# A change to a kernel

A Trainium2 kernel in raw Bass. Each change is traced through the code before it is run; then its result is given, and at the end why.

## The inputs

From the reference program:

~~~python
D_MODEL = 1024
BATCH = 1
SEQ = 512
DEPTH = 2
HEAD_DIM = 64
N_Q_HEADS = 8
N_KV_HEADS = 2
GQA_GROUP = N_Q_HEADS // N_KV_HEADS
WINDOW = 128
ROPE_THETA = 10000.0
RET_HEADS = 4
RET_QK_DIM = 128
RET_V_DIM = 2 * RET_QK_DIM
RET_CHUNK = 128
RET_THETA = 10000.0
D_FF = 4 * D_MODEL
EPS = 1e-6
ATT_Q = N_Q_HEADS * HEAD_DIM
ATT_KV = N_KV_HEADS * HEAD_DIM
RET_QK = RET_HEADS * RET_QK_DIM
RET_V = RET_HEADS * RET_V_DIM
SPLIT_SIZES = (ATT_Q, ATT_KV, ATT_KV, RET_QK, RET_QK, RET_V, RET_V, D_MODEL, D_MODEL)
W_IN = sum(SPLIT_SIZES)
SPLIT_POINTS = tuple(int(v) for v in np.cumsum(SPLIT_SIZES)[:-1])
GRID_W = 64
CTX_LEN = 256
D_MIX = D_MODEL
D_MLSTM = D_MIX // 2
D_NA = D_MIX - D_MLSTM
H_MLSTM = D_MLSTM // HEAD_DIM
H_NA = D_NA // HEAD_DIM
N_GATE = 4 * H_MLSTM
D_IN = 4 * D_MLSTM + 3 * D_NA + N_GATE
MLSTM_CHUNK = 64
NA_ROWS_MAX = 8
NA_COLS = 16
D_FF_2 = 4 * D_MODEL
N_MOD = 6
ROPE_BASE = 10000.0
F_BIAS_LO = 3.0
F_BIAS_HI = 6.0
_drawn_inputs = setup_inputs
def setup_inputs(seed=0):
    out = dict(first_inputs(seed))
    for name, value in second_inputs(seed + 1).items():
        if name != "x":
            out[name + "_2"] = value
    return out
def setup_inputs(seed=0):
    import zlib
    import numpy as np
    out = dict(_drawn_inputs(seed))
    spreads = {}
    factors = {'sinks': 6.938,
     'norm1_g_2': 5.777,
     'mlstm_norm_g_2': 8.0,
     'rpb_2': 8.0,
     'norm2_g_2': 4.381,
     'final_g_2': 2.844}
    for name, (base, spread) in spreads.items():
        noise = np.random.default_rng([zlib.crc32(name.encode()), seed]).standard_normal(out[name].shape)
        drawn = base * np.exp(spread * noise) if base else spread * noise
        out[name] = jnp.asarray(drawn.astype(out[name].dtype))
    for name, factor in factors.items():
        out[name] = (out[name] * factor).astype(out[name].dtype)
    return out
~~~

## The kernel

This version passes the check below. Parts that the changes do not touch are left out, as marked.

~~~python
P = 128
D_MODEL, SEQ, DEPTH = 1024, 512, 2
KT = D_MODEL // P
HALF_KT = KT // 2
TT = SEQ // P
D_FF = 4 * D_MODEL
QUARTERS = D_FF // D_MODEL
EPS = 1e-6
HEAD = 64
WINDOW = 128
ATT_HEADS, ATT_GROUPS = 8, 2
ATT_Q, ATT_KV = 512, 128
RET_HEADS, RET_QK, RET_V = 4, 128, 256
CTX = 256
ALL = CTX + SEQ
# ... lines 16 to 21 stand in the diff
MASKED = -1e30
IN_1 = 48
# ... lines 24 to 50 left out
    at = np.cumsum([0, ATT_Q, ATT_KV, ATT_KV, RET_HEADS * RET_QK, RET_HEADS * RET_QK,
                    RET_HEADS * RET_V, RET_HEADS * RET_V, D_MODEL])
# ... lines 53 to 65 left out
        rows = np.concatenate(pair)
# ... lines 67 to 121 left out
def hybrid_then_dit(nc, dram, out):
# ... lines 123 to 125 left out
    F, R = mybir.dt.float32, mybir.dt.float32r
    ALU, ACT, AX = mybir.AluOpType, mybir.ActivationFunctionType, mybir.AxisListType
    ds = bass.ds
    KB = 1024
    BASE = 16512
    def sb(name, at, shape, dt=F):
        return nc.alloc_sbuf_tensor_at(name, [P, *shape], dt, offset=BASE + int(at))
# ... lines 133 to 138 left out
    CONST = 112 * KB
    c0 = sb("c0", CONST, [3 * P])
    ident, ones, swap_half = c0[:, 0:P], c0[:, P:2 * P], c0[:, 2 * P:3 * P]
# ... lines 142 to 151 left out
    SMALL = VECS + 4 * N_VEC + 24
# ... lines 153 to 158 left out
    tiny = sb("tiny", SMALL + 1088, [2, 16])
    DYN = 135 * KB
# ... lines 161 to 198 left out
    causal = [c2[:, 2 * SEQ:2 * SEQ + P], c2[:, 2 * SEQ + P:2 * SEQ + 2 * P]]
    col_mask = c2[:, 2 * SEQ + 2 * P:C2]
    GATE = CONST + 1536 + 4 * C2
# ... lines 202 to 215 left out
    qn = sb("qn", DYN, [4, ALL])
    kn = sb("kn", DYN + 12 * KB, [4, ALL])
    yn_hi = sb("yn_hi", DYN, [4, ALL], R)
    yn_lo = sb("yn_lo", DYN + 12 * KB, [4, ALL], R)
    vn = sb("vn", DYN + 24 * KB, [ST, H2 * HEAD])
# ... lines 221 to 229 stand in the diff
    qm = sb("qm", 0, [4, ALL])
    km = sb("km", 12 * KB, [4, ALL])
    om = sb("om", OM, [4, ALL])
    hs = sb("hs", DYN + 24 * KB, [ST, H2, HEAD])
# ... lines 234 to 250 left out
    with ctx:
        ps = ctx.enter_context(nc.psum_tensor("ps", [P, 8, SEQ], F))
# ... lines 253 to 260 left out
        bank_read = [sem(f"bank_read{j}") for j in range(RING)]
# ... lines 262 to 283 left out
        units = [(n, g, i) for n in range(TT) for g in range(ATT_GROUPS) for i in range(2)]
        cx_loaded, c2_loaded, xf_done, spilled, reloaded = sem("cx_loaded"), sem("c2_loaded"), sem("xf_done"), sem("spilled"), sem("reloaded")
        mod_ready, gain_ready = sem("mod_ready"), sem("gain_ready")
        z_ready, zrot_ready, ztok_ready, rope_part, rope_2 = sem("z_ready"), sem("zrot_ready"), sem("ztok_ready"), sem("rope_part"), sem("rope_2")
        om_half = sem("om_half")
        bias_loaded = [sem(f"bias_loaded{j}") for j in range(2)]
        bias_ready = sem("bias_ready")
        ns_ready, nsx_done, nsc_done, nmx_done, nneg_ready = sem("ns_ready"), sem("nsx_done"), sem("nsc_done"), sem("nmx_done"), sem("nneg_ready")
        nexp_done, nrec_done, np_ready, npt_ready = sem("nexp_done"), sem("nrec_done"), sem("np_ready"), sem("npt_ready")
        npt_copied, npv_ready, nhi_ready, nlo_ready = sem("npt_copied"), sem("npv_ready"), sem("nhi_ready"), sem("nlo_ready")
# ... lines 294 to 300 left out
        G_VN, G_GATE, G_QM, G_VM, G_OM, G_OUT2, G_UP = 2, 3, 4, 6, 7, 8, 10
        START_2 = DEPTH * G1
# ... lines 303 to 322 stand in the diff
            return list(range(t, CT)) if t < CT else list(range(CT)) + list(range(t, ST))
        def gw_layout(first):
            at, runs, where = 0, [[] for _ in range(ST)], {}
# ... lines 326 to 363 left out
        def _(pe):
# ... lines 365 to 433 left out
                def scores(u):
                    n, g, i = units[u]
                    rows = slice(g * HEAD, (g + 1) * HEAD)
                    keys = slice(max(n - 1, 0) * P, (n + 1) * P)
                    wide = keys.stop - keys.start
                    for e in range(2):
                        last = nc.tensor.matmul(ps[:, 4 + u % 2, e * 2 * P:e * 2 * P + wide], aq[rows, 2 * i + e, n * P:(n + 1) * P],
                                                ak[rows, keys], start=True, stop=True)
                    last.then_inc(sc_ready, 1)
                def weighted(u):
                    n, g, i = units[u]
                    pe.wait_ge(pt_copied, l * N_ATT + (u + 1))
                    if u >= 1:
                        pe.wait_ge(olo_ready, l * N_ATT + u)
                    first = 0 if n else 1
                    for b in range(first, 2):
                        last = nc.tensor.matmul(ps[g * HEAD:(g + 1) * HEAD, 7, 0:2 * P],
                                                av[:, n - 1 + b, g * HEAD:(g + 1) * HEAD], pt_sb[:, u % 2, b, :, :],
                                                start=(b == first), stop=(b == 1))
                    last.then_inc(pv_ready, 1)
# ... lines 454 to 584 left out
            def chunk_2(g, j, hi, lo, need_ctx=True, pads=0, norm=None):
                arrive(g, j, pads)
                for k in range(KT):
                    if norm is not None:
                        pe.wait_ge(hlo_ready, norm * KT + k + 1)
                    last = blocks_2(j, k, hi(k), lo(k), need_ctx)
                last.then_inc(chunk_used, 1 + pads)
            def normed(g, j, need_ctx=True, pads=0, norm=None):
                chunk_2(g, j, lambda k: c_hi[:, k, :], lambda k: c_lo[:, k, :], need_ctx, pads, norm)
            def to_tokens(j, n, x_bank, c_bank):
                pe.wait_ge(z_ready, n + 1)
                for t in range(ST):
                    bank = ps[:, c_bank, t * P:(t + 1) * P] if t < CT else ps[:, x_bank, (t - CT) * P:(t - CT + 1) * P]
# ... lines 598 to 639 stand in the diff
                    if a == 0:
                        pe.wait_ge(lo_ready, g * RING + j + 1)
# ... lines 642 to 655 stand in the diff
                        pe.wait_ge(z_ready, nz + c + 1)
                        nc.tensor.matmul(ps[:, c % 2, :], swap_half, zm[:, c % 2, X], start=True, stop=True).then_inc(zrot_ready, 1)
# ... lines 658 to 684 stand in the diff
                runs, where = gw_layout(first)
                pe.wait_ge(gate_a, L * 3 + 3)
                for t in range(ST):
                    bank = ps[:, 0, t * P:(t + 1) * P] if t < TT else ps[:, 1, (t - TT) * P:(t - TT + 1) * P]
# ... lines 689 to 691 left out
                def scores(h):
                    rows = slice(h % 2 * HEAD, h % 2 * HEAD + HEAD)
                    for s in range(ST):
                        n = h * ST + s
                        b = 2 * (n % 2)
                        t0 = max(first, CT if s >= CT else 0)
                        if s == 0 and h >= 2 and h % 2 == 0:
                            pe.wait_ge(head_done, L * H2 + h - 1)
                        if n >= 2:
                            pe.wait_ge(mg_ready, L * N_UNITS + (n - 1))
                        key = km[rows, h // 2, s * P:(s + 1) * P]
                        nc.tensor.matmul(ps[:, b, t0 * P:SEQ], key, qm[rows, h // 2, t0 * P:SEQ], start=True, stop=True)
                        nc.tensor.matmul(ps[:, b + 1, 0:ALL - SEQ], key, qm[rows, h // 2, SEQ:ALL],
                                         start=True, stop=True).then_inc(ms_ready, 1)
# ... lines 706 to 741 left out
                for f in range(4):
                    for t in range(first, ST):
                        bank = ps[:, 2 * f + 1, t * P:(t + 1) * P] if t < CT else ps[:, 2 * f, (t - CT) * P:(t - CT + 1) * P]
# ... lines 745 to 747 left out
            for L in range(DEPTH):
                need_ctx = L + 1 < DEPTH
                first = 0 if need_ctx else CT
                g0 = START_2 + L * G2
# ... lines 752 to 761 stand in the diff
                        to_tokens(j - 1, nz + j - 1, j - 1, 4 + j - 1)
                to_tokens(3, nz + 3, 3, 7)
                normed(g0 + G_GATE, 0, pads=3)
                for j in range(RING):
# ... lines 766 to 772 stand in the diff
                pe.wait_ge(ylo_ready, L * 4 + 4)
                y_hi = lambda k: ym_hi[:, k, :] if k < 4 else yn_hi[:, k - 4, :]
                y_lo = lambda k: ym_lo[:, k, :] if k < 4 else yn_lo[:, k - 4, :]
                with pe.Fori(0, 2) as i:
# ... lines 777 to 793 left out
        def _(act):
# ... lines 795 to 847 left out
                def take(c):
                    g, j = g0 + (G_RET + c // RING), c % RING
                    act.wait_ge(chunk_used, g * RING + (j + 1))
                    if c >= 2:
                        act.wait_ge(bank_read[(j + 2) % RING], g + (3 if j >= 2 else 2))
                    nc.scalar.activation(stage[:, c % 2, :], ps[:, j, :], ACT.Copy).then_inc(rz_ready, 1)
                    split(g, j)
# ... lines 855 to 946 left out
            def square_2(k, first, read=None):
# ... lines 948 to 951 left out
                nc.scalar.activation(squares_2[k][:, X], x[:, k, :], ACT.Square).then_inc(sq_ready, 1)
            def norm_2(n, first, m, L, col):
                act.wait_ge(sq_used, n + 1)
                nc.scalar.activation(rms[:, 0, first:ST], ps[:, 4, first:ST], ACT.Sqrt, bias=eps[:, 0:1], scale=1.0 / D_MODEL).then_inc(std_ready, 1)
                if m is None:
                    return
                for k in range(KT):
                    act.wait_ge(hf_ready, m * KT + (k + 1))
                    at = L * ADA + col + k
                    if first == 0:
                        nc.scalar.activation(c_hi[:, k, C], hf_2[:, k % 2, C], ACT.Identity, bias=mod[:, 1, at:at + 1])
                    nc.scalar.activation(c_hi[:, k, X], hf_2[:, k % 2, X], ACT.Identity, bias=mod[:, 0, at:at + 1]).then_inc(hhi_ready, 1)
# ... lines 964 to 1032 stand in the diff
                f = slice(64, P)
                act.wait_ge(gate_v, L * 9 + 2)
                nc.scalar.activation(cum_f[f, :], cum_f[f, :], ACT.Exp).then_inc(gate_a, 1)
                act.wait_ge(gate_a, L * 3 + 1)
                nc.scalar.activation(cum_f[f, :], cum_f[f, :], ACT.Ln, bias=ones[f, 0:1]).then_inc(gate_a, 1)
            def gate_rows_end(L):
# ... lines 1039 to 1041 left out
                nc.scalar.activation(key_w[64:P, :], key_w[64:P, :], ACT.Exp, scale=-1.0).then_inc(gate_a, 1)
            def mlstm(L, first):
                runs, where = gw_layout(first)
                last_row = first * P
                def load_maxima(h):
                    act.dma_start(m_row[:, h % 2, :, :], m_spill[:, h, :].rearrange("d (o t) -> o d t", o=1).broadcast_to([P, 2, ALL])).then_inc(m_loaded[h % 2], 16)
# ... lines 1048 to 1096 left out
            act.dma_start(cx[:, :, :], dram["ctx"]).then_inc(cx_loaded, 16)
            act.wait_ge(ada_used, DEPTH * (ADA // 3) + 1)
# ... lines 1099 to 1102 left out
            for L in range(DEPTH):
# ... lines 1104 to 1106 left out
                norm_2(FIRST_MOD + 1 + 2 * L, 0, FIRST_MOD + 2 * L, L, 0)
                act.wait_ge(hlo_ready, (FIRST_MOD + 2 * L + 1) * KT)
                act.dma_start(x_spill, x[:, :, :]).then_inc(spilled, 16)
                act.dma_start(cx_spill, cx[:, :, :]).then_inc(spilled, 16)
# ... lines 1111 to 1123 stand in the diff
                    split(g0 + G_GATE, j)
                neighborhood(L, need_ctx, g0)
                gate_rows(L)
                gate_rows_end(L)
# ... lines 1128 to 1134 stand in the diff
                for k in range(KT):
                    split(g0 + G_OUT2 + k // RING, k % RING)
# ... lines 1137 to 1140 left out
                lo = first * P
# ... lines 1142 to 1166 left out
        def _(dve):
# ... lines 1168 to 1185 left out
                def lower(k):
                    dve.wait_ge(hhi_ready, n * KT + (k + 1))
                    nc.vector.tensor_tensor(h_lo[:, k, :], tmp[:, k % 2, :], h_hi[:, k, :].bitcast(F), ALU.subtract).then_inc(hlo_ready, 1)
# ... lines 1189 to 1226 left out
                def normalised(u):
                    wide = 2 * P if units[u][0] else P
                    c = tiny[:, u % 2, :]
                    dve.wait_ge(exp_done, l * N_ATT + (u + 1))
                    nc.vector.tensor_tensor(c[:, 8:10], c[:, 4:6], c[:, 6:8], ALU.add).then_inc(den_done, 1)
                    dve.wait_ge(den_done, l * (2 * N_ATT) + (2 * u + 1))
                    nc.vector.reciprocal(c[:, 10:12], c[:, 8:10]).then_inc(den_done, 1)
                    dve.wait_ge(den_done, l * (2 * N_ATT) + (2 * u + 2))
                    for e in range(2):
                        last = nc.vector.tensor_scalar(p_sb[:, u % 2, e, 0:wide], p_sb[:, u % 2, e, 0:wide], c[:, 10 + e:11 + e], None, ALU.mult)
                    last.then_inc(p_ready, 1)
# ... lines 1238 to 1413 left out
                def lower(k):
                    dve.wait_ge(hhi_ready, m * KT + (k + 1))
                    at = L * ADA + col + k
                    for part, stream, v, bank in parts:
                        last = nc.vector.scalar_tensor_tensor(c_lo[:, k, part], hf_2[:, k % 2, part], mod[:, v, at:at + 1],
                                                              c_hi[:, k, part].bitcast(F), ALU.add, ALU.subtract)
                    last.then_inc(hlo_ready, 1)
# ... lines 1421 to 1441 left out
            def gate_sums(L):
                fw, bw, both, f = slice(0, 32), slice(32, 64), slice(0, 64), slice(64, P)
                back_c = (bw, slice(CTX - 1, None, -1))
                def scans(dst, first_op, second_op, one, src, step):
                    n = CTX
                    nc.vector.tensor_tensor_scan(dst[fw, :], one(fw, ALL), src[fw, :], 0.0, first_op, second_op)
                    nc.vector.tensor_tensor_scan(dst[bw, C][:, ::-1], one(bw, n), src[bw, C][:, ::-1], 0.0, first_op, second_op).then_inc(gate_v, 1)
                    dve.wait_ge(gate_v, L * 9 + step)
                    nc.vector.tensor_tensor_scan(dst[bw, X][:, ::-1], one(bw, SEQ), src[bw, X][:, ::-1], dst[bw, 0:1], first_op, second_op).then_inc(gate_v, 1)
                    dve.wait_ge(gate_v, L * 9 + step + 1)
                dve.wait_ge(gate_a, L * 3 + 2)
                nc.vector.scalar_tensor_tensor(run_m[both, :], gates[f, :], 0.0, cum_f[f, :], ALU.min, ALU.subtract).then_inc(gate_v, 1)
                dve.wait_ge(gate_v, L * 9 + 3)
                scans(cum_f, ALU.mult, ALU.add, lambda rows, n: ones[rows, 0:1].broadcast_to([32, n]), run_m, 4)
                nc.vector.tensor_tensor(key_w[both, :], gates[both, :], cum_f[both, :], ALU.subtract).then_inc(gate_v, 1)
                dve.wait_ge(gate_v, L * 9 + 6)
                same = {ALL: lambda r: key_w[r, :], CTX: lambda r: key_w[r, C][:, ::-1], SEQ: lambda r: key_w[r, X][:, ::-1]}
# ... lines 1459 to 1477 stand in the diff
                        tokens(j, L * 8 + 4 + j, [vm[:, s, 2 * j:2 * j + 2, 0:HEAD] for s in (slice(0, CT), slice(CT, ST))], c % 2, 2)
                        return
                    dve.wait_ge(z_ready, L * 16 + 5 + c)
                    if n:
                        dve.wait_ge(rope_2, n)
                    nc.vector.tensor_tensor(rope_a[:, :], zm[:, j % 2, X], rope_cos, ALU.mult).then_inc(rope_part, 1)
                    dve.wait_ge(zrot_ready, n + 1)
                    nc.vector.tensor_tensor(rope_b[:, :], ps[:, c % 2, :], rope_sin, ALU.mult).then_inc(bank_read[j], 1)
                    dve.wait_ge(rope_part, n + 1)
# ... lines 1487 to 1521 stand in the diff
                runs, where = gw_layout(first)
# ... lines 1523 to 1532 left out
                def scored(h, a=0, b=ST):
                    for s in range(a, b):
# ... lines 1535 to 1537 left out
                        bank = 2 * (n % 2)
# ... lines 1539 to 1599 left out
                def lower(f):
                    dve.wait_ge(yhi_ready, L * 4 + (f + 1))
                    nc.vector.tensor_tensor(ym_lo[:, f, lo:ALL], yu[:, f, lo:ALL], ym_hi[:, f, lo:ALL].bitcast(F), ALU.subtract).then_inc(ylo_ready, 1)
# ... lines 1603 to 1627 left out
            for L in range(DEPTH):
# ... lines 1629 to 1637 left out
                nc.vector.tensor_scalar(gates[:, X], ps[:, 0, :], b, None, ALU.add).then_inc(bank_read[0], 1)
                dve.wait_ge(bank_read[0], g0 + G_GATE + 3)
                neighborhood(L, need_ctx, g0)
                gate_rows(L)
# ... lines 1642 to 1648 stand in the diff
                    for j in range(RING):
                        add_to_stream(g0 + i + G_OUT2, j, i * 4 + j, L * ADA + 2 * KT, need_ctx)
                modulated(FIRST_MOD + 2 + 2 * L, first, FIRST_MOD + 2 * L + 1, L, V_N2, 3 * KT)
                lo = first * P
                with dve.Fori(0, QUARTERS) as q:
                    with dve.Fori(0, 2) as i:
                        g = g0 + q * 4 + i + G_UP
                        def hidden_lower_2(j):
                            done = q * KT + i * 4 + ((DEPTH + L) * N_MLP + j + 1)
                            dve.wait_ge(uhi_ready, done)
                            one = (slice(None), ds(i * 4 + j, 1), slice(lo, ALL))
                            nc.vector.tensor_tensor(u2_lo[one].rearrange("p o t -> p (o t)"), hf_2[:, j % 2, lo:ALL],
                                                    u2_hi[one].rearrange("p o t -> p (o t)").bitcast(F), ALU.subtract).then_inc(ulo_ready, 1)
# ... lines 1662 to 1669 left out
                        dve.wait_ge(ulo_ready, q * KT + i * 4 + ((DEPTH + L) * N_MLP + RING))
# ... lines 1671 to 1675 left out
def constants_2():
    import numpy as np
    f = np.float32
    p = np.arange(P)
    pos = np.arange(SEQ)
    inv = f(10000.0) ** (-np.arange(16, dtype=f) / f(16))
    d = p % 32
# ... lines 1683 to 1699 stand in the diff
    for g in range(4):
        out[32 * g:32 * g + H2] = b[:, g * H2:(g + 1) * H2].T
# ... lines 1702 to 1727 left out
    dram = {n: nc.dram_tensor(f"in_{n}", list(a.shape), mybir.dt.float32, kind="ExternalInput").ap() for n, a in arrays.items()}
# ... lines 1729 to 1733 left out
~~~

## The check

Each version is built for the chip and then run in the instruction-level simulator with its race detector on. The run must end, and the outputs must be finite and agree with the reference within bounds. A version can fail by a data race, a semaphore race, a deadlock, NaN or inf, wrong values, a read of memory that it has not written, or a refusal by the build. The simulator fills memory that was never written with NaN and refuses most reads of bytes that still belong to an earlier tile.

## Change 1, to the kernel above

~~~diff
--- before.py
+++ after.py
@@ -16,6 +16,7 @@
 ST = ALL // P
 CT = CTX // P
 GRID_W, GRID_ROWS, NA_COLS, NA_ROWS = 64, 8, 16, 8
+NA_KEYS = 2 * P
 H2 = 8
 NMOD = 6
 RING, RAW = 4, 2
@@ -221,9 +222,9 @@
     vm = sb("vm", DYN + 36 * KB, [ST, H2, HEAD + 1])
     OM = DYN + 36 * KB + 4 * ST * H2 * (HEAD + 1)
     AFTER = OM + 12 * KB
-    bias = sb("bias", OM + 10 * KB, [2, (2 * NA_ROWS - 2) * GRID_W])
-    sn = sb("sn", GATE + 3 * KB, [3, ALL])
-    pn = sb("pn", OM + 17 * KB, [2, ALL])
+    bias = sb("bias", OM + 10 * KB, [2, 2, 2 * NA_KEYS])
+    sn = sb("sn", GATE + 3 * KB, [2, 2, NA_KEYS + CTX])
+    pn = sb("pn", OM + 18 * KB, [2, NA_KEYS + CTX])
     zm = sb("zm", OM, [2, ALL])
     rope_a = sb("rope_a", OM + 6 * KB, [SEQ])
     rope_b = sb("rope_b", OM + 8 * KB, [SEQ])
@@ -303,20 +304,26 @@
         X, C = slice(CTX, ALL), slice(0, CTX)
         FIRST_MOD = 2 * DEPTH
         N_UNITS = H2 * ST
+        PAIR_UNITS = H2 // 2 * ST
+        N_X = H2 // 2 * TT
         def natt_units(need_ctx):
-            return [(h, c, t) for c, n in ((0, TT), (1, CT if need_ctx else 0)) for h in range(H2) for t in range(n)]
+            return [(hp, c, t) for c, n in ((0, TT), (1, CT if need_ctx else 0)) for hp in range(H2 // 2) for t in range(n)]
         M_TILES = 12
         def place(u, need_ctx):
-            return u if need_ctx else 3 * (u // 2) + u % 2
+            return (2 if need_ctx else 3) * u + 1
         def tiles_after(u, units, need_ctx, late):
             last = [max(v for v in range(len(units)) if place(v, need_ctx) <= 4 * c + 3 + late) for c in range(M_TILES - 1)]
             return [c for c, v in enumerate(last) if v + 1 == u]
-        N_FILLS = 2 * H2 * TT + H2 * CT
-        def fills_before(u, units):
-            return sum(1 if c else 2 for h, c, t in units[:u])
         def group_end(u, units):
-            h, c, t = units[u]
-            return c * H2 + h if t + 1 == (CT if c else TT) else None
+            hp, c, t = units[u]
+            return c * (H2 // 2) + hp if t + 1 == (CT if c else TT) else None
+        def by_column(ap):
+            return ap.rearrange("p (c r) -> p r c", r=GRID_ROWS)
+        def by_row(ap):
+            return ap.rearrange("p (r c) -> p r c", c=GRID_W)
+        EDGE = NA_COLS // 2
+        def edge_queries(ap):
+            return ap.rearrange("p (a q) -> p a q", q=P // 2)[:, 0:8:7, :]
         def key_tiles(d, t):
             if d == 0:
                 return list(range(t + 1))
@@ -598,42 +605,53 @@
                     last = nc.tensor.transpose(bank, zm[:, j % 2, t * P:(t + 1) * P], ident)
                 last.then_inc(ztok_ready, 1)
             def neighborhood(L, need_ctx, g0):
-                units, base, nz = natt_units(need_ctx), L * N_UNITS, L * 16 + 4
+                units, base, nz = natt_units(need_ctx), L * PAIR_UNITS, L * 16 + 4
                 def scores(u):
-                    h, c, t = units[u]
-                    rows = slice(h % 2 * HEAD, h % 2 * HEAD + HEAD)
-                    if u >= 2:
-                        pe.wait_ge(nneg_ready, base + (u - 1))
+                    hp, c, t = units[u]
                     if u >= 1:
                         pe.wait_ge(nsc_done, base + u)
+                        pe.wait_ge(nsx_done, L * N_X + min(u, N_X))
+                    halves = [slice(0, HEAD), slice(HEAD, P)]
                     at = (0 if c else CTX) + t * P
-                    query = qn[rows, h // 2, at:at + P]
+                    queries = [qn[r, hp, at:at + P] for r in halves]
+                    if t == 0:
+                        keys = [kn[r, hp, X].rearrange("p (s k) -> p s k", k=P)[:, 0:TT:TT - 1, :] for r in halves]
+                    else:
+                        keys = [kn[r, hp, at - P:at + P] for r in halves]
                     if not c:
-                        nc.tensor.matmul(ps[:, 3 + u % 2, :], query, kn[rows, h // 2, X], start=True, stop=True)
-                    nc.tensor.matmul(ps[:, 5, 0:CTX], query, kn[rows, h // 2, C], start=True, stop=True).then_inc(ns_ready, 1)
-                def by_key(u, part):
-                    h, c, t = units[u]
-                    if part == 1 and c:
-                        return
-                    fills = fills_before(u, units) + part
+                        for e in range(2):
+                            nc.tensor.matmul(ps[:, 3 + e, 0:NA_KEYS], queries[e], keys[e], start=True, stop=True)
+                    for e in range(2):
+                        last = nc.tensor.matmul(ps[:, 3 + e, NA_KEYS:NA_KEYS + CTX], queries[e], kn[halves[e], hp, C], start=True, stop=True)
+                    last.then_inc(ns_ready, 1)
+                def by_key(u):
+                    hp, c, t = units[u]
                     pe.wait_ge(np_ready, base + (u + 1))
-                    if fills:
-                        pe.wait_ge(npt_copied, L * N_FILLS + fills)
-                    of_x = part == 0 and not c
-                    for s in range(TT if of_x else CT):
-                        at = s * P + (CTX if of_x else 0)
-                        last = nc.tensor.transpose(ps[:, 6, s * P:(s + 1) * P], sn[:, u % 3, at:at + P], ident)
+                    if u >= 1:
+                        pe.wait_ge(npt_copied, base + u)
+                    at = NA_KEYS if c else 0
+                    for e in range(2):
+                        for s in range(2 if c else 4):
+                            last = nc.tensor.transpose(ps[:, 5 + e, s * P:(s + 1) * P], sn[:, u % 2, e, at + s * P:at + (s + 1) * P], ident)
                     last.then_inc(npt_ready, 1)
                 def weighted(u):
-                    h, c, t = units[u]
-                    rows = slice(h % 2 * HEAD, h % 2 * HEAD + HEAD)
-                    pe.wait_ge(npt_copied, L * N_FILLS + fills_before(u + 1, units))
-                    if c * H2 + h >= 2 and t == 0:
-                        pe.wait_ge(nlo_ready, L * (2 * H2) + c * H2 + h - 1)
-                    keys = CT if c else ST
-                    for s in range(keys):
-                        last = nc.tensor.matmul(ps[rows, 7, t * P:(t + 1) * P], vn[:, s, h * HEAD:(h + 1) * HEAD],
-                                                pn[:, u % 2, s * P:(s + 1) * P], start=(s == 0), stop=(s == keys - 1))
+                    hp, c, t = units[u]
+                    pe.wait_ge(npt_copied, base + (u + 1))
+                    if c * (H2 // 2) + hp >= 1 and t == 0:
+                        pe.wait_ge(nlo_ready, L * H2 + c * (H2 // 2) + hp)
+                    local = [] if c else [CT, CT + TT - 1] if t == 0 else [CT + t - 1, CT + t]
+                    tiles = local + list(range(CT))
+                    for s, tile in enumerate(tiles):
+                        for e in range(2):
+                            rows = slice(e * HEAD, (e + 1) * HEAD)
+                            if c:
+                                bank = ps[rows, 7, t * P:(t + 1) * P]
+                            elif t == 0:
+                                bank = edge_queries(ps[rows, 7, :])
+                            else:
+                                bank = ps[rows, 7, t * P - P // 2:t * P + P // 2]
+                            last = nc.tensor.matmul(bank, vn[:, tile, (2 * hp + e) * HEAD:(2 * hp + e + 1) * HEAD],
+                                                    pn[:, e, s * P:(s + 1) * P], start=(s == 0), stop=(s == len(tiles) - 1))
                     last.then_inc(npv_ready, 1)
                 def parts(c, a, b):
                     g, j = g0 + G_QM + c // RING, c % RING
@@ -642,14 +660,15 @@
                         pe.wait_ge(bank_read[(j + 2) % RING], g + (3 if j >= 2 else 2))
                     if a == KT:
                         pe.wait_ge(bank_read[(j + 3) % RING], g + (3 if j >= 1 else 2))
-                    for i in range(a, b):
+                    end = 2 * KT if need_ctx or c >= RING else KT
+                    for i in range(a, min(b, end)):
                         k = i % KT
                         w = slice(k * P, (k + 1) * P)
                         part, bank = (X, ps[:, c % 2, :]) if i < KT else (C, ps[:, 2, 0:CTX])
                         nc.tensor.matmul(bank, w_hi[:, j, w], c_hi[:, k, part], start=(k == 0), stop=False)
                         nc.tensor.matmul(bank, w_hi[:, j, w], c_lo[:, k, part], start=False, stop=False)
                         last = nc.tensor.matmul(bank, w_lo[:, j, w], c_hi[:, k, part], start=False, stop=(k == KT - 1))
-                    if b == 2 * KT:
+                    if b == end:
                         last.then_inc(chunk_used, 1)
                 def finish(c):
                     if c < 2 * RING:
@@ -658,27 +677,23 @@
                     else:
                         to_tokens(c, nz + c, c % 2, 2)
                 scores(0)
-                scores(1)
                 at = {place(u, need_ctx): u for u in range(len(units))}
                 for c in range(M_TILES):
                     for q in range(4):
                         u = at.get(4 * c + q)
-                        if u is not None and u >= 1:
-                            by_key(u - 1, 1)
-                        parts(c, 4 * q, 4 * q + 2)
                         if u is not None:
-                            if u + 2 < len(units):
-                                scores(u + 2)
-                            by_key(u, 0)
-                        parts(c, 4 * q + 2, 4 * q + 4)
-                        if u is not None and u >= 1:
-                            weighted(u - 1)
+                            if u >= 1:
+                                weighted(u - 1)
+                            if u + 1 < len(units):
+                                scores(u + 1)
+                        parts(c, 4 * q, 4 * q + 4)
+                        if u is not None:
+                            by_key(u)
                         if q == 0 and c:
                             finish(c - 1)
-                by_key(len(units) - 1, 1)
                 weighted(len(units) - 1)
                 finish(M_TILES - 1)
-                pe.wait_ge(nlo_ready, L * (2 * H2) + group_end(len(units) - 1, units) + 1)
+                pe.wait_ge(nlo_ready, L * H2 + group_end(len(units) - 1, units) + 1)
                 for j in range(RING):
                     pe.wait_ge(bank_read[j], g0 + G_VM + 3)
             def mlstm(L, first):
@@ -752,10 +767,9 @@
                 nz = L * 16
                 norm_2(FIRST_MOD + 1 + 2 * L, 0, g0 - 1 if L else None)
                 pe.wait_ge(c2_loaded, 16)
-                with pe.Fori(0, G_VN) as i:
-                    normed(g0 + i, 0, norm=FIRST_MOD + 2 * L)
-                    for j in range(1, RING):
-                        normed(g0 + i, j)
+                for i in range(G_VN):
+                    for j in range(RING):
+                        normed(g0 + i, j, need_ctx or i > 0, norm=None if i or j else FIRST_MOD + 2 * L)
                 for j in range(RING):
                     normed(g0 + G_VN, j)
                     if j > 0:
@@ -766,7 +780,7 @@
                     pe.wait_ge(bank_read[j], g0 + G_GATE + 3)
                 neighborhood(L, need_ctx, g0)
                 for j in range(RING):
-                    normed(g0 + G_OM, j)
+                    normed(g0 + G_OM, j, need_ctx)
                 for j in range(RING):
                     pe.wait_ge(bank_read[j], g0 + G_OM + 3)
                 mlstm(L, first)
@@ -964,69 +978,67 @@
             def z_slot(g, j):
                 act.wait_ge(chunk_used, g * RING + (j + 1))
                 act.wait_ge(bank_read[(j + 2) % RING], g + (3 if j >= 2 else 2))
-            def copy_out(g, j, x_bank, c_bank):
+            def copy_out(g, j, x_bank, c_bank, columns=False):
                 z_slot(g, j)
                 nc.scalar.activation(zm[:, j % 2, C], ps[:, c_bank, 0:CTX], ACT.Copy)
-                nc.scalar.activation(zm[:, j % 2, X], ps[:, x_bank, :], ACT.Copy).then_inc(z_ready, 1)
+                dst, src = zm[:, j % 2, X], ps[:, x_bank, :]
+                if columns:
+                    dst, src = by_column(dst), by_row(src)
+                nc.scalar.activation(dst, src, ACT.Copy).then_inc(z_ready, 1)
                 split(g, j)
-            def load_bias(L, h):
-                act.dma_start(bias[:, h % 2, :], dram["rpb"][L, h, :, :]).then_inc(bias_loaded[h % 2], 16)
+            def load_bias(L, hp):
+                act.dma_start(bias[:, hp % 2, :, :], dram["rpb"][L, hp, :, :, :]).then_inc(bias_loaded[hp % 2], 16)
             def neighborhood(L, need_ctx, g0):
-                units, base = natt_units(need_ctx), L * N_UNITS
+                units, base = natt_units(need_ctx), L * PAIR_UNITS
                 def context_scores(u):
                     act.wait_ge(ns_ready, base + (u + 1))
-                    if u >= 3:
-                        act.wait_ge(npt_ready, L * N_FILLS + fills_before(u - 2, units))
-                    nc.scalar.activation(sn[:, u % 3, C], ps[:, 5, 0:CTX], ACT.Copy, scale=HEAD ** -0.5).then_inc(nsc_done, 1)
-                def by_key(u, part):
-                    if part == 1 and units[u][1]:
+                    if u >= 2:
+                        act.wait_ge(npt_ready, base + (u - 1))
+                    nc.scalar.activation(sn[:, u % 2, :, NA_KEYS:NA_KEYS + CTX], ps[:, 3:5, NA_KEYS:NA_KEYS + CTX], ACT.Copy,
+                                         scale=HEAD ** -0.5).then_inc(nsc_done, 1)
+                def by_key(u):
+                    if u >= 1:
+                        act.wait_ge(npv_ready, base + u)
+                    act.wait_ge(npt_ready, base + (u + 1))
+                    wide = CTX if units[u][1] else NA_KEYS + CTX
+                    nc.scalar.activation(pn[:, :, 0:wide], ps[:, 5:7, 0:wide], ACT.Copy).then_inc(npt_copied, 1)
+                def upper(u):
+                    hp, c, t = units[u]
+                    act.wait_ge(npv_ready, base + (u + 1))
+                    if c:
+                        nc.scalar.activation(yn_hi[:, hp, C], ps[:, 7, 0:CTX], ACT.Copy).then_inc(nhi_ready, 1)
                         return
-                    if u >= 2:
-                        act.wait_ge(npv_ready, base + (u - 1))
-                    act.wait_ge(npt_ready, L * N_FILLS + fills_before(u, units) + part + 1)
-                    if part == 0 and not units[u][1]:
-                        nc.scalar.activation(pn[:, u % 2, X], ps[:, 6, :], ACT.Copy).then_inc(npt_copied, 1)
-                        return
-                    nc.scalar.activation(pn[:, u % 2, C], ps[:, 6, 0:CTX], ACT.Copy).then_inc(npt_copied, 1)
-                def upper(u):
-                    h, c, t = units[u]
-                    rows = slice(h % 2 * HEAD, h % 2 * HEAD + HEAD)
-                    act.wait_ge(npv_ready, base + (u + 1))
-                    part = C if c else X
-                    nc.scalar.activation(yn_hi[rows, h // 2, part], ps[rows, 7, 0:part.stop - part.start], ACT.Copy).then_inc(nhi_ready, 1)
-                    if not c and h + 2 < H2:
-                        load_bias(L, h + 2)
+                    nc.scalar.activation(by_row(yn_hi[:, hp, X]), by_column(ps[:, 7, :]), ACT.Copy).then_inc(nhi_ready, 1)
+                    if hp + 2 < H2 // 2:
+                        load_bias(L, hp + 2)
                 def take(c):
                     g, j = g0 + G_QM + c // RING, c % RING
                     if c >= 2 * RING:
                         copy_out(g, j, c % 2, 2)
                         return
                     z_slot(g, j)
-                    nc.scalar.activation((qm, km)[c // RING][:, j, C], ps[:, 2, 0:CTX], ACT.Copy)
+                    if need_ctx or c >= RING:
+                        nc.scalar.activation((qm, km)[c // RING][:, j, C], ps[:, 2, 0:CTX], ACT.Copy)
                     nc.scalar.activation(zm[:, j % 2, X], ps[:, c % 2, :], ACT.Copy).then_inc(z_ready, 1)
                     split(g, j)
                 act.wait_ge(spilled, (L + 1) * 32)
-                context_scores(0)
-                for u in range(len(units)):
-                    wide = CTX if units[u][1] else ALL
-                    if u >= 2:
-                        by_key(u - 2, 1)
-                    if u >= 3 and group_end(u - 3, units) is not None:
-                        upper(u - 3)
+                for u, (hp, c, t) in enumerate(units):
+                    lo = NA_KEYS if c else 0
+                    if u >= 2 and group_end(u - 2, units) is not None:
+                        upper(u - 2)
+                    context_scores(u)
                     act.wait_ge(nneg_ready, base + (u + 1))
-                    nc.scalar.activation(sn[:, u % 3, 0:wide], sn[:, u % 3, 0:wide], ACT.Exp, bias=tiny[:, u % 2, 0:1],
-                                         accum_out=tiny[:, u % 2, 1:2]).then_inc(nexp_done, 1)
-                    if u + 1 < len(units):
-                        context_scores(u + 1)
+                    for e in range(2):
+                        last = nc.scalar.activation(sn[:, u % 2, e, lo:NA_KEYS + CTX], sn[:, u % 2, e, lo:NA_KEYS + CTX], ACT.Exp,
+                                                    bias=tiny[:, u % 2, e:e + 1], accum_out=tiny[:, u % 2, 2 + e:3 + e])
+                    last.then_inc(nexp_done, 1)
                     if u >= 1:
-                        by_key(u - 1, 0)
-                    for c in tiles_after(u, units, need_ctx, 0):
-                        take(c)
-                by_key(len(units) - 2, 1)
-                by_key(len(units) - 1, 0)
+                        by_key(u - 1)
+                    for i in tiles_after(u, units, need_ctx, 0):
+                        take(i)
+                by_key(len(units) - 1)
                 take(M_TILES - 1)
-                by_key(len(units) - 1, 1)
-                for u in range(len(units) - 3, len(units)):
+                for u in range(len(units) - 2, len(units)):
                     if group_end(u, units) is not None:
                         upper(u)
             def gate_rows(L):
@@ -1111,13 +1123,19 @@
                 for t, dst in enumerate((qn, kn)):
                     for j in range(RING):
                         act.wait_ge(chunk_used, (g0 + t) * RING + (j + 1))
-                        nc.scalar.activation(dst[:, j, C], ps[:, 4 + j, 0:CTX], ACT.Copy)
-                        nc.scalar.activation(dst[:, j, X], ps[:, j, :], ACT.Copy).then_inc(bank_read[j], 1)
+                        if need_ctx or t:
+                            nc.scalar.activation(dst[:, j, C], ps[:, 4 + j, 0:CTX], ACT.Copy)
+                        one, bank = by_column(dst[:, j, X]), by_row(ps[:, j, :])
+                        if t == 0:
+                            nc.scalar.activation(one[:, :, 0:2 * EDGE].rearrange("p r (a c) -> p r a c", a=2),
+                                                 bank.rearrange("p r (a c) -> p r a c", c=EDGE)[:, :, 0:GRID_W // EDGE:GRID_W // EDGE - 1, :], ACT.Copy)
+                            one, bank = one[:, :, 2 * EDGE:GRID_W], bank[:, :, EDGE:GRID_W - EDGE]
+                        nc.scalar.activation(one, bank, ACT.Copy).then_inc(bank_read[j], 1)
                         split(g0 + t, j)
                 load_bias(L, 0)
                 load_bias(L, 1)
                 for j in range(RING):
-                    copy_out(g0 + G_VN, j, j, 4 + j)
+                    copy_out(g0 + G_VN, j, j, 4 + j, columns=True)
                 split(g0 + G_GATE, 0)
                 for j in range(1, RING):
                     act.sem_inc(bank_read[j], 1)
@@ -1128,7 +1146,8 @@
                 act.wait_ge(bank_read[3], g0 + G_VM + 3)
                 for j in range(RING):
                     act.wait_ge(chunk_used, (g0 + G_OM) * RING + (j + 1))
-                    nc.scalar.activation(om[:, j, C], ps[:, 4 + j, 0:CTX], ACT.Tanh, scale=0.5)
+                    if need_ctx:
+                        nc.scalar.activation(om[:, j, C], ps[:, 4 + j, 0:CTX], ACT.Tanh, scale=0.5)
                     nc.scalar.activation(om[:, j, X], ps[:, j, :], ACT.Tanh, scale=0.5).then_inc(bank_read[j], 1)
                     split(g0 + G_OM, j)
                 mlstm(L, first)
@@ -1459,19 +1478,24 @@
                 scans(run_m, ALU.max, ALU.max, lambda rows, n: same[n](rows), key_w, 7)
                 nc.vector.tensor_tensor(key_w[f, :], cum_f[both, :], run_m[both, :], ALU.add).then_inc(gate_v, 1)
             def neighborhood(L, need_ctx, g0):
-                units, base = natt_units(need_ctx), L * N_UNITS
+                units, base = natt_units(need_ctx), L * PAIR_UNITS
                 def normalised(u):
-                    wide = CTX if units[u][1] else ALL
+                    lo = NA_KEYS if units[u][1] else 0
                     dve.wait_ge(nexp_done, base + (u + 1))
-                    nc.vector.reciprocal(tiny[:, u % 2, 2:3], tiny[:, u % 2, 1:2]).then_inc(nrec_done, 1)
+                    nc.vector.reciprocal(tiny[:, u % 2, 6:8], tiny[:, u % 2, 2:4]).then_inc(nrec_done, 1)
                     dve.wait_ge(nrec_done, base + (u + 1))
-                    nc.vector.tensor_scalar(sn[:, u % 3, 0:wide], sn[:, u % 3, 0:wide], tiny[:, u % 2, 2:3], None, ALU.mult).then_inc(np_ready, 1)
+                    for e in range(2):
+                        last = nc.vector.tensor_scalar(sn[:, u % 2, e, lo:NA_KEYS + CTX], sn[:, u % 2, e, lo:NA_KEYS + CTX],
+                                                       tiny[:, u % 2, 6 + e:7 + e], None, ALU.mult)
+                    last.then_inc(np_ready, 1)
                 def lower(u):
-                    h, c, t = units[u]
-                    rows, part = slice(h % 2 * HEAD, h % 2 * HEAD + HEAD), C if c else X
-                    dve.wait_ge(nhi_ready, L * (2 * H2) + group_end(u, units) + 1)
-                    nc.vector.tensor_tensor(yn_lo[rows, h // 2, part], ps[rows, 7, 0:part.stop - part.start],
-                                            yn_hi[rows, h // 2, part].bitcast(F), ALU.subtract).then_inc(nlo_ready, 1)
+                    hp, c, t = units[u]
+                    dve.wait_ge(nhi_ready, L * H2 + group_end(u, units) + 1)
+                    if c:
+                        nc.vector.tensor_tensor(yn_lo[:, hp, C], ps[:, 7, 0:CTX], yn_hi[:, hp, C].bitcast(F), ALU.subtract).then_inc(nlo_ready, 1)
+                        return
+                    nc.vector.tensor_tensor(by_row(yn_lo[:, hp, X]), by_column(ps[:, 7, :]), by_row(yn_hi[:, hp, X].bitcast(F)),
+                                            ALU.subtract).then_inc(nlo_ready, 1)
                 def take(c):
                     n, j, g = L * 8 + c, c % RING, g0 + G_QM + c // RING
                     if c >= 2 * RING:
@@ -1487,35 +1511,35 @@
                     dve.wait_ge(bank_read[j], g + 3)
                     nc.vector.tensor_tensor((qm, km)[c // RING][:, j, X], rope_a[:, :], rope_b[:, :], ALU.add).then_inc(rope_2, 1)
                 nc.vector.memset(vm[:, :, :, HEAD:HEAD + 1], 1.0)
-                for u, (h, c, t) in enumerate(units):
-                    wide = CTX if c else ALL
+                for u, (hp, c, t) in enumerate(units):
+                    lo = NA_KEYS if c else 0
                     if c == 0 and t == 0:
-                        table = bias[:, h % 2, :].rearrange("p (e k) -> p e k", k=GRID_W)
-                        dve.wait_ge(bias_loaded[h % 2], (L * 4 + h // 2 + 1) * 16)
-                        nc.vector.tensor_tensor(table, table, col_mask.rearrange("p (o k) -> p o k", o=1).broadcast_to([P, 2 * NA_ROWS - 2, GRID_W]),
-                                                ALU.add).then_inc(bias_ready, 1)
-                        dve.wait_ge(bias_ready, L * H2 + h + 1)
-                    dve.wait_ge(ns_ready, base + (u + 1))
-                    if u >= 3:
-                        dve.wait_ge(npt_ready, L * N_FILLS + fills_before(u - 2, units))
+                        dve.wait_ge(bias_loaded[hp % 2], (L * 2 + hp // 2 + 1) * 16)
+                        for e in range(2):
+                            table = bias[:, hp % 2, e, :].rearrange("p (k r) -> p k r", r=GRID_ROWS)
+                            last = nc.vector.tensor_tensor(table, table, col_mask.rearrange("p (k o) -> p k o", o=1).broadcast_to([P, GRID_W, GRID_ROWS]),
+                                                           ALU.add)
+                        last.then_inc(bias_ready, 1)
+                        dve.wait_ge(bias_ready, L * (H2 // 2) + hp + 1)
                     if not c:
-                        at = (NA_ROWS - 2 - 2 * t) * GRID_W
-                        nc.vector.scalar_tensor_tensor(sn[:, u % 3, X], ps[:, 3 + u % 2, :], HEAD ** -0.5, bias[:, h % 2, at:at + SEQ],
-                                                       ALU.mult, ALU.add).then_inc(nsx_done, 1)
-                        dve.wait_ge(nsx_done, L * (H2 * TT) + h * TT + t + 1)
-                    if u >= 1:
-                        normalised(u - 1)
+                        dve.wait_ge(ns_ready, base + (u + 1))
+                        if u >= 2:
+                            dve.wait_ge(npt_ready, base + (u - 1))
+                        at = NA_KEYS if t else 0
+                        nc.vector.scalar_tensor_tensor(sn[:, u % 2, :, 0:NA_KEYS], ps[:, 3:5, 0:NA_KEYS], HEAD ** -0.5,
+                                                       bias[:, hp % 2, :, at:at + NA_KEYS], ALU.mult, ALU.add).then_inc(nsx_done, 1)
+                        dve.wait_ge(nsx_done, L * N_X + u + 1)
                     dve.wait_ge(nsc_done, base + (u + 1))
-                    nc.vector.tensor_reduce(tiny[:, u % 2, 3:4], sn[:, u % 3, 0:wide], AX.X, ALU.max).then_inc(nmx_done, 1)
+                    nc.vector.tensor_reduce(tiny[:, u % 2, 4:6], sn[:, u % 2, :, lo:NA_KEYS + CTX], AX.X, ALU.max).then_inc(nmx_done, 1)
                     dve.wait_ge(nmx_done, base + (u + 1))
-                    nc.vector.tensor_scalar(tiny[:, u % 2, 0:1], tiny[:, u % 2, 3:4], -1.0, None, ALU.mult).then_inc(nneg_ready, 1)
-                    if u >= 3 and group_end(u - 3, units) is not None:
-                        lower(u - 3)
+                    nc.vector.tensor_scalar(tiny[:, u % 2, 0:2], tiny[:, u % 2, 4:6], -1.0, None, ALU.mult).then_inc(nneg_ready, 1)
+                    if u >= 2 and group_end(u - 2, units) is not None:
+                        lower(u - 2)
+                    normalised(u)
                     for i in tiles_after(u, units, need_ctx, 1):
                         take(i)
-                normalised(len(units) - 1)
                 take(M_TILES - 1)
-                for u in range(len(units) - 3, len(units)):
+                for u in range(len(units) - 2, len(units)):
                     if group_end(u, units) is not None:
                         lower(u)
             def mlstm(L, first):
@@ -1642,7 +1666,7 @@
                 gate_sums(L)
                 for j in range(RING):
                     dve.wait_ge(bank_read[j], g0 + G_OM + 3)
-                    nc.vector.tensor_scalar(om[:, j, :], om[:, j, :], 0.5, 0.5, ALU.mult, ALU.add).then_inc(om_half, 1)
+                    nc.vector.tensor_scalar(om[:, j, first * P:ALL], om[:, j, first * P:ALL], 0.5, 0.5, ALU.mult, ALU.add).then_inc(om_half, 1)
                 mlstm(L, first)
                 dve.wait_ge(reloaded, (L + 1) * 32)
                 with dve.Fori(0, 2) as i:
@@ -1683,17 +1707,28 @@
     ang = np.where((d < 16)[:, None], (pos // GRID_W).astype(f)[None, :], (pos % GRID_W).astype(f)[None, :]) * inv[d % 16][:, None]
     cos, sin = np.cos(ang), np.sin(ang) * np.where(p % HEAD < 32, -1, 1)[:, None]
     key, query = p[:, None], p[None, :]
-    col = p % GRID_W
-    start = np.clip(col - NA_COLS // 2, 0, GRID_W - NA_COLS)[:, None]
-    c = np.arange(GRID_W)[None, :]
-    window = np.where((c >= start) & (c < start + NA_COLS), 0.0, MASKED)
+    window = []
+    for queries, keys in grid_columns():
+        start = np.clip(queries - NA_COLS // 2, 0, GRID_W - NA_COLS)[:, None]
+        window.append(np.where((keys >= start) & (keys < start + NA_COLS), 0.0, MASKED))
     causal = [np.where(seen, 0.0, -MASKED) for seen in (key <= query, key >= query)]
-    return np.concatenate([cos, sin, *causal, window], axis=1).astype(f)
+    return np.concatenate([cos, sin, *causal, *window], axis=1).astype(f)
+def grid_columns():
+    import numpy as np
+    local = np.arange(P) // GRID_ROWS
+    edge = np.where(local < 8, local, local + GRID_W - 16)
+    near = np.concatenate([np.arange(16), np.arange(GRID_W - 16, GRID_W)])[None, :]
+    return (edge, near), (local + 8, np.arange(32)[None, :])
 def bias_tiles(rpb):
     import numpy as np
-    p, e, k = np.arange(P)[:, None, None], np.arange(1, 2 * NA_ROWS - 1)[None, :, None], np.arange(GRID_W)[None, None, :]
-    dc = np.clip(k - p % GRID_W + NA_COLS - 1, 0, 2 * NA_COLS - 2)
-    return np.ascontiguousarray(rpb[:, :, e - p // GRID_W, dc].reshape(*rpb.shape[:2], P, -1))
+    row = np.arange(GRID_ROWS)
+    dr = row[None, None, :] - (np.arange(P) % GRID_ROWS)[:, None, None] + NA_ROWS - 1
+    out = []
+    for queries, keys in grid_columns():
+        dc = np.clip(keys - queries[:, None] + NA_COLS - 1, 0, 2 * NA_COLS - 2)[:, :, None]
+        out.append(rpb[:, :, dr, dc].reshape(*rpb.shape[:2], P, -1))
+    both = np.concatenate(out, axis=3)
+    return np.ascontiguousarray(both.reshape(DEPTH, H2 // 2, 2, P, -1).transpose(0, 1, 3, 2, 4))
 def gate_columns(b):
     import numpy as np
     out = np.zeros((P, b.shape[0]), np.float32)
~~~

### Trace

1. The hunks, in order.
   - Constants: NA_KEYS = 256.
   - SBUF: bias becomes [2,2,512], sn [2,2,512], pn [2,512] at OM+18 KB.
   - Helpers: head-pair units, place, group_end, by_column, by_row, edge_queries.
   - PE neighborhood: scores go to banks 3 and 4, transposes to 5 and 6, outputs to 7. parts stops at KT for unused context.
   - PE main loop: Fori is unrolled, and context is skipped for q and om in the last layer.
   - ACT: column-major copies, neighborhood, q/k copies, om.
   - DVE: neighborhood on pairs, om range.
   - Host: window and bias tables.

2. Space. sn takes 2·2·512·4 = 8192 bytes, against 9216 before. bias runs from OM+10 KB to OM+18 KB and pn from OM+18 KB to OM+22 KB; the old pn ended at OM+23 KB. rope_b ends at OM+10 KB. Nothing grows past its old end.

3. Does the column-major layout select the right keys?
   - For t = 0 the queries are columns 0..7 and 56..63, and the key slice `[:, 0:TT:TT - 1, :]` takes tiles 0 and 3, columns 0..15 and 48..63. The window starts are 0 and 48, so both fit.
   - For t = 1, qn position 128 is original column 8. Keys `at - P:at + P` are columns 0..31, and query column 8+l needs columns l..l+15, which lie inside.
   - For t = 3, the queries are columns 40..55 and the keys 32..63, with the same local offsets.
   - The host tables use queries `local + 8` and keys 0..31, and the row index is key row minus query row plus 7. The two masks total 32+32 = 64 columns, the old width of col_mask. The layout agrees.

4. Does the output land in place? `edge_queries` picks blocks 0 and 7 of 64, columns 0..63 and 448..511 of bank 7. For t = 1 the slice is 64:192, for t = 3 it is 320:448. Together they fill 512. pn tiles 0..3 pair with `local + list(range(CT))`; context units use pn tiles 0 and 1 with vn tiles 0 and 1. `by_row(yn_hi)` from `by_column(ps)` restores row order.

5. Accumulation bits. In bank 7 the two heads write rows 0:64 and 64:128, which are different quadrants. The Trainium skill's PSUM page says a first matmul clears its bank only in the quadrants written, so the interleaved groups do not clear each other. In scores, the two row tiles e = 0 and e = 1 write banks 3 and 4, never the same bank.

6. Counts. PAIR_UNITS = 4·6 = 24 and N_X = 16. Layer 0 has 24 units, so base 24 in layer 1 is exact. nsx reaches 16 in layer 0; `min(u, N_X)` caps the wait. nlo counts 8 groups in layer 0, matching `L * H2`. bias_loaded gets two loads per slot per layer: hp = 3 waits (0+1+1)·16 = 32, which is met.

7. Can the engines wait on each other? With context, units stand at slots 1, 3, ..., 47.
   - At slot 3 (u = 1) PE runs weighted(0), which needs ACT's by_key(0). That follows exp(1), which needs scores(1), issued at slot 1. It closes.
   - At slot 4 finish(0) needs ACT take(0), placed after iteration 2 because of `v + 1 == u`. Iteration 2 needs scores(2) (slot 3) and by_key(1) (slot 3). It closes.
   - Last trip: by_key(23) at slot 47, then weighted(23) and finish(11); ACT runs by_key(23) and then take(11).
   - Without context, slots are 3u+1. At slot 4, scores(2) and by_key(1) precede finish(0), and ACT's take(0) follows iteration 1. DVE's take(0) follows iteration 2, whose score was issued at slot 4. No cycle.

8. Buffer reuse. sn slot u%2 is rewritten after npt_ready reaches base+u-1, so unit u-2 has been transposed. pn is rewritten after npv_ready = base+u. The tiny columns 0:2, 2:4, 4:6, 6:8 are disjoint, and the reuse at u+2 follows `nexp_done` and `nrec_done`. yn_hi overlays qn of the same hp and part, written only after the last weighted of that group. Closed.

9. Skipped context in layer 1. There are no context units there, so qn[:, :, C] is unread, and mlstm's qm slice starts at t0 = CT. DVE halves om only from first*P. In parts, end = KT makes b = 8 raise chunk_used once. The remaining readers of om are left out; nothing printed reads the skipped half.

10. PE against the readers of banks 3 and 4: scores(u+1) waits for both `nsc_done` and `nsx_done` of unit u. Bank 7 waits for nlo at a group's start. Banks 5 and 6 wait for npt_copied. All closed.

11. Do ACT and DVE meet in a bank?
   - ACT runs `act.wait_ge(ns_ready, base + (u + 1))` and then reads `ps[:, 3:5, NA_KEYS:NA_KEYS + CTX]`. DVE waits for the same ns_ready value and reads `ps[:, 3:5, 0:NA_KEYS]`.
   - For u = 0 neither waits for the other's read of these banks. ACT's only further wait is npt_ready, from u = 2 on, and DVE has the same one. DVE waits for `nsc_done` only after its scalar_tensor_tensor.
   - Removed: ACT read bank 5 while DVE read bank 3 + u%2, so the old pair never met.
   - Now both read banks 3 and 4 on all 128 partitions, released by one increment, for 16 units per layer. Columns differ and both are reads, so no byte changes.
   - The Trainium skill's PSUM page states that two engines in one bank and quadrant at once collide, ScalarE read against VectorE read and disjoint columns included, with wrong data returned. This stays open.

12. Weighing. Layout, counts, deadlock and reuse close. The one finding is step 11: unordered ACT and DVE accesses to the same banks, released together on the first unit. It is a bank conflict by the chip's rule, although a check that needs one write would let the read pair through. The forecast is a bank conflict, held with moderate confidence.

Verdict before the run: it fails with a data race (chance of passing: 45 in 100).

### Result

The version failed with a data race.

~~~text
PsumBankConflict: PSUM bank conflict (core 0): Activation READ(ps) and the earlier DVE READ(ps) both use PSUM bank 3, partitions 0-31, and nothing orders them: the earlier instruction is DVE instruction #1149 and engine Activation is only synchronized with DVE instructions through #1145.
Prior Instruction I-13662 : DVE TensorScalarPtr wait:S[ns_ready]>=1 out=[dt.float32@sn_122_set:[[2048, 128], [512, 2], [1, 256]]] in=[dt.float32@ps_set+1536:[[4096, 128], [512, 2], [1, 256]], 0.125, dt.float32@bias_121_set:[[2048, 128], [512, 2], [1, 256]]] op0=AluOpType.mult reverse0=False op1=AluOpType.add reverse1=False apply_transpose=False is_tensor_scalar_addr=False is_scalar_tensor_tensor=True is_tensor_tensor_scan=False negate_second_output=False  update:S[nsx_done]++1
Current Instruction I-10200 : ACT Activation wait:S[ns_ready]>=1 out=[dt.float32@sn_122_set+256:[[2048, 128], [512, 2], [1, 256]]] in=[dt.float32@ps_set+1792:[[4096, 128], [512, 2], [1, 256]], 0, 0.125, 0] func=ActivationFunctionType.Copy  update:S[nsc_done]++1
~~~

## Trying a fix

Step 11 found it: for u = 0 `ns_ready` >= 1 releases both DVE #1149, I-13662 (ps+1536), and ACT I-10200 (ps+1792) into bank 3. ACT must instead wait for `nsx_done`, which I-13662 raises; DVE already waits for `nsc_done` afterwards.

~~~diff
--- before.py
+++ after.py
@@ -995,4 +995,6 @@
                     if u >= 2:
                         act.wait_ge(npt_ready, base + (u - 1))
+                    if not units[u][1]:
+                        act.wait_ge(nsx_done, L * N_X + u + 1)
                     nc.scalar.activation(sn[:, u % 2, :, NA_KEYS:NA_KEYS + CTX], ps[:, 3:5, NA_KEYS:NA_KEYS + CTX], ACT.Copy,
                                          scale=HEAD ** -0.5).then_inc(nsc_done, 1)
~~~

ACT now reads banks 3 and 4 only after DVE's read of the same unit, and the next unit's scores still wait for both. The count is DVE's own, u + 1 within N_X = 16 per layer; context units have no DVE read. No cycle appears, because DVE raises `nsx_done` before it waits for `nsc_done`, and ACT waited for `nneg_ready` of that unit next anyway. A later fault hidden by this one remains the main risk. Chance of passing: 82 in 100.

The patched version passed the check.

The run confirms that this order removes the reported conflict and that no later fault was behind it in the simulator; the patched version was not run on a chip. The patch cures the fault and gives up the overlap of the two reads, which the bank rule forbids. "ACT must instead wait" is false twice: the `ns_ready` wait stays beside the new one, and DVE could have waited for ACT's read.

## Why change 1 failed

The deciding rule stands in the Trainium skill's PSUM page: two engines may not be in one bank and quadrant at once, two reads at disjoint columns included. Before the change separate banks kept the pair apart, so no semaphore between the readers was needed. The page reports error status and wrong data, so on a chip the outputs could be wrong; it was not run there.

The trace in hindsight. The forecast was right, by the true cause, which step 11 decided. The result settles the doubt that step 12 left open, "a check that needs one write would let the read pair through": the check reports a pair of reads too.

Step 2 is false in "Nothing grows past its old end". The old `bias` held 2·14·64·4 = 7168 bytes and ended at OM+17 KB; the new one ends at OM+18 KB. It is harmless, because `pn` moved to OM+18 KB and the region ends at OM+22 KB, against OM+23 KB before.

Step 9 leaves the remaining readers of `om` open, on lines left out. The patched version passed with that hunk unchanged.

To carry over. When a change moves the operands of two engines into one PSUM bank and 32-partition quadrant, check that a semaphore orders the two engines' accesses even if both only read and their columns are disjoint; a shared producer's increment releases both at once.
